# A change to a kernel

A Trainium2 kernel in raw Bass. Each change is traced through the code before it is run; then its result is given, and at the end why.

## The inputs

From the reference program:

~~~python
D_MODEL = 1024
BATCH = 1
SEQ = 4096
DEPTH = 1
N_MEM = 256
D_MIX = D_MODEL
D_GLA = D_MIX // 2
GLA_HEADS = 4
GLA_DK = (D_GLA // 2) // GLA_HEADS
GLA_DV = D_GLA // GLA_HEADS
GLA_RANK = 16
GLA_NORMALIZER = 16.0
CHUNK = 64
D_POOL = D_MIX // 4
POOL_WINDOWS = (2, 4, 8, 16)
POOL_GROUP = D_POOL // len(POOL_WINDOWS)
D_MEM = D_MIX - D_GLA - D_POOL
MEM_HEADS = 4
MEM_DH = D_MEM // MEM_HEADS
EPS = 1e-6
SPLIT_SIZES = (
    GLA_HEADS * GLA_DK,
    GLA_HEADS * GLA_DK,
    D_GLA,
    GLA_RANK,
    D_GLA,
    D_POOL,
    D_POOL,
    D_MEM,
    D_MEM,
)
D_IN = int(sum(SPLIT_SIZES))
SPLIT_IDX = [int(i) for i in np.cumsum(SPLIT_SIZES)[:-1]]
kernel_name = "hybrid_gla_pool_memxattn_block"
_drawn_inputs = setup_inputs
def setup_inputs(seed: int = 0) -> dict:
    key = jax.random.key(seed)
    ks = jax.random.split(key, 14)
    f = jnp.float32
    return {
        "x": jax.random.normal(ks[0], (BATCH, SEQ, D_MODEL), f),
        "mem": jax.random.normal(ks[1], (BATCH, N_MEM, D_MODEL), f),
        "norm_g": 1.0 + 0.02 * jax.random.normal(ks[2], (D_MODEL,), f),
        "w_in": jax.random.normal(ks[3], (D_MODEL, D_IN), f) * D_MODEL ** -0.5,
        "w_gk_up": jax.random.normal(ks[4], (GLA_RANK, GLA_HEADS * GLA_DK), f) * GLA_RANK ** -0.5,
        "b_gk": 0.01 * jax.random.normal(ks[5], (GLA_HEADS * GLA_DK,), f),
        "gla_norm_g": 1.0 + 0.02 * jax.random.normal(ks[6], (GLA_DV,), f),
        "pool_w": jax.random.normal(ks[7], (len(POOL_WINDOWS), POOL_GROUP, POOL_GROUP), f) * POOL_GROUP ** -0.5,
        "pool_scale": 1.0 + 0.02 * jax.random.normal(ks[8], (D_POOL,), f),
        "mem_norm_g": 1.0 + 0.02 * jax.random.normal(ks[9], (D_MODEL,), f),
        "w_mem_kv": jax.random.normal(ks[10], (D_MODEL, 2 * D_MEM), f) * D_MODEL ** -0.5,
        "w_out": jax.random.normal(ks[11], (D_MIX, D_MODEL), f) * D_MIX ** -0.5,
        "final_g": 1.0 + 0.02 * jax.random.normal(ks[12], (D_MODEL,), f),
    }
def setup_inputs(seed=0):
    import zlib
    import numpy as np
    out = dict(_drawn_inputs(seed))
    spreads = {}
    factors = {'norm_g': 3.26,
     'b_gk': 52.401,
     'gla_norm_g': 194.51,
     'pool_scale': 110.64,
     'mem_norm_g': 63.144,
     'final_g': 24.219}
    for name, (base, spread) in spreads.items():
        noise = np.random.default_rng([zlib.crc32(name.encode()), seed]).standard_normal(out[name].shape)
        drawn = base * np.exp(spread * noise) if base else spread * noise
        out[name] = __import__('jax').numpy.asarray(drawn.astype(out[name].dtype))
    for name, factor in factors.items():
        out[name] = (out[name] * factor).astype(out[name].dtype)
    return out
~~~

## The kernel

This version passes the check below. Parts that the changes do not touch are left out, as marked.

~~~python
from contextlib import ExitStack
import numpy as np
import concourse.bass as bass
from concourse import mybir
ALU = mybir.AluOpType
ACT = mybir.ActivationFunctionType
AX = mybir.AxisListType
F32 = mybir.dt.float32
F16 = mybir.dt.float16
I32 = mybir.dt.int32
BF16 = mybir.dt.bfloat16
P = 128
D = 1024
KT = D // P
TB = 256
NT = TB // P
CHUNK = 64
NC = TB // CHUNK
HEADS = 4
DK = 64
DV = 128
RANK = 16
NPAIR = HEADS // 2
NMEM = 256
MT = NMEM // P
# ... lines 26 to 41 left out
O_X, O_XS, O_MIX, O_T, O_U, O_QB = 0, 8192, 24576, 32768, 41216, 43392
O_KD, O_KE, O_V, O_GATE, O_MHL = 47488, 49536, 51584, 55680, 63872
O_KAB, O_ST, O_S, O_Y, O_QM, O_SG, O_TP, O_END = 72064, 76160, 80256, 85376, 89472, 91520, 95616, 103808
QK, GV, UM, GG, PM = range(5)
NPROD = 7
# ... lines 47 to 62 left out
STAGES = 3
# ... lines 64 to 86 left out
def hybrid_block(nc, xt, x, memt, w_qk, w_v, w_qm, w_g, w_p, w_ut, w_gk_up, vecs, pool_w, counts, w_mem, w_out,
                 final_g, out):
    NB = xt.shape[0]
    ctx = ExitStack()
    with ctx:
        def sb(name, shape, dt):
            return ctx.enter_context(nc.sbuf_tensor(name, shape, dt))
        def sem(name):
            return ctx.enter_context(nc.semaphore(name))
        wres = sb("wres", [P, 2 * NPROD, 2 * 4 * 256], F16)
        wv = sb("wv", [P, 2, KT, 512], F16)
        ring = sb("ring", [P, SLOTS, 2 * 4 * 256], F16)
        wlr = sb("wlr", [P, KT, 2 * RANK], F16)
        arena = sb("arena", [P, O_END // 4], F32)
        ident = sb("ident", [P, P], F32)
        ident16 = sb("ident16", [P, P], F16)
# ... lines 103 to 106 left out
        kst = sb("kst", [P, NPAIR, 2, 2, NMEM], F16)
        vm = sb("vm", [P, 2, MT, 256], F16)
# ... lines 109 to 113 left out
        dec = sb("dec", [P, NPAIR, NC], F32)
# ... lines 115 to 125 left out
        def view(off, shape, dt):
            size = int(np.prod(shape)) * (2 if dt in (F16, BF16) else 4)
# ... lines 128 to 137 left out
        gg_d = nc.dram_tensor("gate_parts", (P, NPROD + 1, 2048), F16).ap()
        pm_d = nc.dram_tensor("side_parts", (P, NPROD + 1, 2048), F16).ap()
        fold_d = nc.dram_tensor("fold_parts", (P, KT, 256), F32).ap()
        wo_d = nc.dram_tensor("out_parts", (P, 2, 4, 2, 2, 512), F16).ap()
        xb = view(O_X, [KT, TB], F32)
        xs = view(O_XS, [2, 2, 4, 512], F16)
# ... lines 144 to 155 left out
        phl = [view(O_T + 4096 + 2048 * b, [2, 2, NMEM], F16) for b in range(2)]
        ub = view(O_U, [2, HALO + TB], F32)
        qb = view(O_QB, [NPAIR, 2, TB], F32)
        kd = view(O_KD, [NPAIR, TB], F32)
        ke = view(O_KE, [NPAIR, TB], F32)
# ... lines 161 to 163 left out
        mhl = view(O_MHL, [2, KT, TB], F16)
        pt = view(O_XS + 8192, [NPAIR, 8, TB], F16)
        ket = view(O_KAB, [NT, HEADS, DK], F32)
        sT = view(O_ST, [NT, 2 * NPAIR, P], F32)
        S = view(O_S, [NC + 1, NPAIR, P], F32)
        yb = view(O_Y, [D], F32)
        qst = view(O_QM, [NPAIR, 2, TB], F16)
# ... lines 171 to 180 left out
        rg16 = [wres[:, 8:10, :].rearrange("p s c -> p (s c)"), view(O_TP, [4096], F16)]
# ... lines 182 to 197 left out
        spare = [view(o, [2048], F16) for o in (O_SG, O_KAB, O_V)]
        wot = [ap.rearrange("p (h r c) -> p h r c", h=2, r=2)
               for ap in (spare[1], spare[2], spare[0], fg[:, :].bitcast(F16))]
# ... lines 201 to 237 left out
            return xb[:, 4 * k:4 * k + 4, t * P:(t + 1) * P]
        def x_part(r, b):
            return xs[:, b // 4, r, b % 4, :].rearrange("p (k t) -> p k t", k=4)
        def cut(ap, t):
            return ap[:, :, t * P:(t + 1) * P]
# ... lines 243 to 249 stand in the diff
        def region3(g, name):
            return region(g, name).rearrange("p (j t) -> p j t", j=2)
        def col(n):
            return sca[:, n:n + 1]
        sw, iw, sc_in = sca[:, 0:5], sca[:, 8:13], sca[:, 16:21]
# ... lines 255 to 265 left out
        c_out = {QK: (qtmp, kd), UM: (ub[:, :, HALO:], qtmp), GG: (gate[:, 0:2, :], gate[:, 2:4, :]),
                 PM: (gate[:, 4:6, :], gate[:, 6:8, :])}
        d_vec, d_late, d_up, d_mem, d_wut, d_x, d_res, d_store = (
            sem(n) for n in ("d_vec", "d_late", "d_up", "d_mem", "d_wut", "d_x", "d_res", "d_store"))
        d_slot = [sem(f"d_slot{s}") for s in range(SLOTS)]
# ... lines 271 to 276 stand in the diff
            sem(n) for n in ("built", "ident_ok", "zeroed", "kept", "mem_sq", "mem_sum", "mem_ms", "mem_rs",
                             "mem_n"))
        mem_kv, fold_done, fold_out = (sem(n) for n in ("mem_kv", "fold_done", "fold_out"))
        max_in, w_sq, w_tot, tops, o_sq2 = (sem(n) for n in ("max_in", "w_sq", "w_tot", "tops", "o_sq2"))
        g_ready, w_scaled, kv_scaled, o_scaled = (sem(n) for n in ("g_ready", "w_scaled", "kv_scaled", "o_scaled"))
        hi_vk, lo_vk, hi_o, lo_o, hi_wv, lo_wv, hi_lr, lo_lr = (
            sem(n) for n in ("hi_vk", "lo_vk", "hi_o", "lo_o", "hi_wv", "lo_wv", "hi_lr", "lo_lr"))
        hi_c, lo_c, cb_ok = (sem(n) for n in ("hi_c", "lo_c", "cb_ok"))
        pe_f = {QK: sem("pe_qk"), UM: sem("pe_um"), GG: sem("pe_gg"), PM: sem("pe_pm")}
        cp = {QK: sem("cp_qk"), UM: sem("cp_um"), GG: sem("cp_gg"), PM: sem("cp_pm")}
        ad = {QK: sem("ad_qk"), UM: sem("ad_um"), GG: sem("ad_gg"), PM: sem("ad_pm")}
# ... lines 288 to 294 stand in the diff
            sem(n) for n in ("ket_out", "p_exp", "p_hi", "rb_st", "x_hi", "o_sq", "o_st", "m_hi"))
        z_ok, gk_ok, b_ok, bl_ok, q_ok, dec_ok, kd_ok, ke_ok, pooled, y_add, y_ok = (
            sem(n) for n in ("z_ok", "gk_ok", "b_ok", "bl_ok", "q_ok", "dec_ok", "kd_ok", "ke_ok", "pooled",
                             "y_add", "y_ok"))
        sT_ok, max_ok, nmax_ok, rs_ok, s_ok, pt_out, xn_ok, og_ok, mix_g, mix_m, mix_p, mmax_ok, m_lo = (
            sem(n) for n in ("sT_ok", "max_ok", "nmax_ok", "rs_ok", "s_ok", "pt_out", "xn_ok", "og_ok",
                             "mix_g", "mix_m", "mix_p", "mmax_ok", "m_lo"))
        w_sum, halo_ok, sq_add, p_lo, x_lo, m_all, s_carry, sg_ok = (
            sem(n) for n in ("w_sum", "halo_ok", "sq_add", "p_lo", "x_lo", "m_all", "s_carry", "sg_ok"))
        m_st, sc_ok, cut_ok = (sem(n) for n in ("m_st", "sc_ok", "cut_ok"))
        d_tail = [sem(f"d_tail{t}") for t in range(NT)]
        half_max, y_gain, y_end = (sem(n) for n in ("half_max", "y_gain", "y_end"))
        block = ctx.enter_context(nc.Block())
        def run_blocks(eng, step, tail):
            step(0, True, False, False)
            step(1, False, True, False)
            step(2, False, False, False)
            step(3, False, False, False)
            with eng.Fori(WHOLE, NB - 1) as i:
                step(i, False, False, False)
            step(NB - 1, False, False, True)
            tail(NB)
# ... lines 317 to 331 left out
        def _(sp):
# ... lines 333 to 344 left out
            def gates_in(chunks):
                for c in chunks:
                    to_slot(GG_SLOT[c], gg_d[:, c, :])
            def sides_in(chunks):
                for c in chunks:
                    to_slot(PM_SLOT[c], pm_d[:, c, :])
# ... lines 351 to 358 stand in the diff
                for c in cs:
                    to_slot(WHOLE_SLOT[g][c], dram[:, KEPT[g][c], :])
            def tile_in(k):
                if k >= STAGES:
                    sp.wait_ge(o_sq2, k - STAGES + 1)
                sp.dma_start(stage[k % STAGES], w_out[:, k, :]).then_inc(d_tile[k % STAGES], 16)
            def tile_again(k):
                n = AGAIN_STAGE[k % 4]
                if k >= 4:
                    sp.wait_ge(lo_o, k - 3)
                elif n == STAGES:
                    sp.wait_ge(pe_pv, 1)
# ... lines 371 to 376 stand in the diff
            def made_out(n):
                g, c = MADE[n]
                sp.wait_ge(lo_c, COMBINED + n + 1)
                dram = (gg_d if g == GG else pm_d)[:, c, :].rearrange("p (r k c) -> p r k c", r=2, k=4)
                for r in range(2):
                    sp.dma_start(dram[:, r, :, :], place[n][:, r, :, :]).then_inc(d_new if n else d_new0, 16)
# ... lines 383 to 398 left out
            def step(i, first, second, last):
                if not last:
# ... lines 401 to 404 left out
                else:
                    sp.wait_ge(x_lo, x_base(NB))
                    for t in range(NT):
                        sp.dma_start(yt[t], x[(NB - 1) * TB + t * P:(NB - 1) * TB + (t + 1) * P, :]).then_inc(d_tail[t], 16)
                if first:
                    sp.wait_ge(fold_out, 4)
                    sp.dma_start(fold_d, rum[:, :, 0:256]).then_inc(d_fold, 16)
                    sp.wait_ge(lo_wv, 2)
                    sp.wait_ge(lo_c, LATER[QK] + 4)
                    sp.wait_ge(lo_lr, 1)
                    for n in range(STAGES):
                        tile_in(n)
# ... lines 417 to 428 stand in the diff
                if is_whole(i):
                    if second:
                        for k in range(KT):
                            if k < 4:
                                tile_again(k + 4)
# ... lines 434 to 444 left out
                    sp.wait_ge(pe_f[GG], 3 * i + 3)
                    out_in(((0, 1), (0, 2), (0, 3), (1, 1)))
                    sp.wait_ge(pe_f[PM], 3 * i + 3)
# ... lines 448 to 452 left out
                else:
                    sp.wait_ge(pe_f[GG], 3 * i + 1)
                    sides_in((1, 2, 3))
                    sp.wait_ge(pe_f[GG], 3 * i + 2)
                    sides_in((4, 5, 6))
                    residual(i - 1, 0)
                    sp.wait_ge(pe_f[GG], 3 * i + 3)
                    out_in(((1, 0),))
                    sp.wait_ge(pe_f[PM], 3 * i + 1)
                    out_in(((0, 0), (0, 1), (0, 2)))
                    sp.wait_ge(pe_f[PM], 3 * i + 2)
# ... lines 464 to 469 stand in the diff
                    sp.wait_ge(pe_out, 4 * i - 1)
                    whole_in(GG, gg_d, (0, 1, 2))
                    whole_in(PM, pm_d, (3,))
                    sp.wait_ge(pe_out, 4 * i)
                    whole_in(GG, gg_d, (3,))
                    whole_in(PM, pm_d, (0, 1, 2))
                elif not last:
# ... lines 477 to 481 left out
                store(i - 1, 1)
            def tail(n):
                r = (n - 1) * TB
                sp.wait_ge(y_end, 1)
                sp.dma_start(out[r:r + P, :], yt[0]).then_inc(d_store, 16)
                sp.wait_ge(y_end, 2)
                sp.dma_start(out[r + P:r + TB, 512:], yt[1][:, 512:]).then_inc(d_store, 16)
                sp.wait_ge(d_store, 16 * (NT * n + 1))
            run_blocks(sp, step, tail)
        @block.tensor
        def _(pe):
            def rms_sum(n):
                pe.wait_ge(sq_add, 3 * (n + 1))
                nc.tensor.matmul(bank[3][:, 0:TB], ones[:, :], sq[:, 0, :], start=True, stop=True).then_inc(pe_rb, 1)
            def total(g):
                pe.wait_ge(w_sq, 2 * (g + 1))
                nc.tensor.matmul(all_w[g], ones[:, :], w_top[:, 2 * g:2 * g + 1], start=True, stop=False)
# ... lines 499 to 503 left out
            def memory_kv():
                pe.wait_ge(d_mem, 32)
                pe.wait_ge(mem_n, KT)
                for j in range(2):
                    for k in range(KT):
                        mm = nc.tensor.matmul(bank[6][:, j * NMEM:(j + 1) * NMEM], wmraw[:, k, j * P:(j + 1) * P],
                                              memb[:, k, :], start=k == 0, stop=k == KT - 1)
                mm.then_inc(mem_kv, 1)
                pe.wait_ge(lr_out, 1)
                rms_sum(1)
                for j in range(MT):
                    for k in range(KT):
                        mm = nc.tensor.matmul(bank[7][:, j * 256:(j + 1) * 256], memb[:, k, j * P:(j + 1) * P],
                                              wmraw[:, k, 256:512], start=k == 0, stop=k == KT - 1)
                mm.then_inc(mem_kv, 1)
            def fold_pool():
                pe.wait_ge(d_wut, 16)
                pe.wait_ge(d_up, 32)
                for n in range(KT // 2):
                    if n >= 2:
                        pe.wait_ge(fold_out, n - 1)
                    for k in (2 * n, 2 * n + 1):
                        for g in range(2):
                            mm = nc.tensor.matmul(bank[4 + 2 * (n % 2)][:, (k % 2) * 256 + g * P:(k % 2) * 256 + g * P + P],
                                                  wut[:, k, g * P:(g + 1) * P], pwb[:, g, :], start=True, stop=True)
                    mm.then_inc(fold_done, 1)
# ... lines 530 to 534 left out
            def split(ap, tiles, parts):
                last = (tiles - 1, 2)
                for k in range(tiles):
                    for n, (a, b) in enumerate(((0, 0), (0, 1), (1, 0))):
                        lhs, rhs = parts(k, a, b)
                        mm = nc.tensor.matmul(ap, lhs, rhs, start=k == 0 and n == 0, stop=(k, n) == last)
                return mm
            def whole(i, g, row, b):
                for j in range(2):
                    ap = bank[b][:, j * TB:(j + 1) * TB]
                    for k in range(KT):
# ... lines 546 to 551 left out
                        for n, (p, r) in enumerate(((0, 0), (0, 1), (1, 0))):
                            mm = nc.tensor.matmul(ap, whole_parts[g][c][:, p, k % 4, j * P:(j + 1) * P],
                                                  xs[:, 0, r, q:q + 2, (k % 4) * P:(k % 4 + 1) * P],
                                                  start=k == 0 and n == 0, stop=k == KT - 1 and n == 2)
                mm.then_inc(pe_f[g], 1 + row)
            def product(i, g, c, b, name):
# ... lines 558 to 567 left out
                for j in range(2):
                    ap = region(g, name)[:, j * P:(j + 1) * P]
                    for k in range(4):
                        for n, (p, r) in enumerate(((0, 0), (0, 1), (1, 0))):
                            mm = nc.tensor.matmul(ap, w[:, p, k, j * P:(j + 1) * P], x_part(r, b)[:, k, :],
                                                  start=fresh and j == 0 and k == 0 and n == 0, stop=k == 3 and n == 2,
                                                  skip_group_check=True)
                return mm
            def phase(i, g, n):
# ... lines 577 to 581 left out
                for c, b, name in PHASES[n]:
                    mm = product(i, g, c, b, name)
                mm.then_inc(pe_f[g], 1)
# ... lines 585 to 587 left out
            def out_proj(j, n, arrived=None):
                t, h = n // 2, n % 2
                if n == 0:
                    pe.wait_ge(m_hi, j + 1)
                    pe.wait_ge(m_lo, j + 1)
# ... lines 593 to 599 left out
            def mix_sum(n):
                pe.wait_ge(mmax_ok, n + 1)
# ... lines 602 to 606 left out
            def step(i, first, second, last):
# ... lines 608 to 614 left out
                for r in range(2):
                    for half in range(2):
                        for g in range(4):
# ... lines 618 to 620 left out
                            mm = nc.tensor.matmul(bank[3][32 * g:32 * g + 32, 0:TB], wlr[:, k, :], rhs,
                                                  start=r == 0 and half == 0, stop=r == 1 and half == 1)
                mm.then_inc(pe_lr, 1)
# ... lines 624 to 636 left out
                else:
                    pe.wait_ge(mix_g, 2 * i)
                for j in range(2):
                    mm = nc.tensor.matmul(bank[5][:, j * TB:(j + 1) * TB], up4[:, j * P:(j + 1) * P],
                                          lrs[:, :], start=True, stop=True)
                mm.then_inc(pe_logit, 1)
# ... lines 643 to 668 left out
                elif is_whole(i):
# ... lines 670 to 675 left out
                    pe.wait_ge(mix_m, i)
# ... lines 677 to 691 left out
                else:
                    pe.wait_ge(mix_m, i)
# ... lines 694 to 709 left out
                    if not last:
                        rms_sum(i + 1)
                    pe.wait_ge(ad[QK], 4 * (i + 1))
                    values(0).then_inc(pe_v, 1)
                    values(1).then_inc(pe_v, 1)
                pe.wait_ge(ke_ok, i + 1)
                pe.wait_ge(kd_ok, i + 1)
                pe.wait_ge(q_ok, 2 * (i + 1))
# ... lines 718 to 724 stand in the diff
                        n = t * NPAIR + p
                        mm = nc.tensor.transpose(bank[4][:, n * P:(n + 1) * P], ke[:, p, t * P:(t + 1) * P],
                                                 ident[:, :])
                mm.then_inc(pe_ket, 1)
                for t in range(NT):
                    for p in range(NPAIR):
                        n = t * NPAIR + p
                        for odd in range(2):
                            for h in range(2):
                                r = slice(64 * h, 64 * h + 64)
                                c = slice((2 * t + odd) * CHUNK, (2 * t + odd + 1) * CHUNK)
                                mm = nc.tensor.matmul(bank[6 + h][64 * odd:64 * odd + 64, n * CHUNK:(n + 1) * CHUNK],
                                                      kd[r, p, c], qb[r, p, h, c], start=True, stop=True,
                                                      skip_group_check=True)
                mm.then_inc(pe_sc, 1)
                def mem_scores(n):
                    t, p, b = n // NPAIR, n % NPAIR, 2 + n % 2
                    if n == 0:
                        pe.wait_ge(qm_lo, 2 * (i + 1))
                    if n == 1 and not last:
# ... lines 745 to 747 left out
                    for h in range(2):
                        for r in range(2):
                            mm = nc.tensor.matmul(bank[b][:, h * NMEM:(h + 1) * NMEM], qst[:, p, h, t * P:(t + 1) * P],
                                                  kst[:, p, h, r, :], start=r == 0, stop=r == 1)
                    mm.then_inc(pe_ms, 1)
                def states(t):
                    for p in range(NPAIR):
                        for odd in range(2):
                            for e in range(2):
                                rows, h = slice(64 * odd, 64 * odd + 64), 2 * p + e
                                n = t * NPAIR + p
                                mm = nc.tensor.matmul(bank[5 - odd][64 * e:64 * e + 64, n * DV:(n + 1) * DV],
# ... lines 760 to 775 stand in the diff
                            nc.tensor.matmul(bank[b][:, h * TB + t * P:h * TB + (t + 1) * P],
                                             v[:, t, (2 * p + h) * DV:(2 * p + h + 1) * DV],
                                             sT[:, t, 2 * p + h, :], start=t == 0 and h == 0, stop=False,
                                             skip_group_check=True)
                    o3 = bank[b][:, :].rearrange("p (h t) -> p h t", h=2)
                    for c in range(NC):
                        mm = nc.tensor.matmul(o3[:, :, c * CHUNK:(c + 1) * CHUNK], S[:, c, p, :],
                                              qb[:, p, :, c * CHUNK:(c + 1) * CHUNK], start=False,
                                              stop=c == NC - 1, skip_group_check=True)
                    mm.then_inc(pe_o, 1)
                def head_ms(p):
                    pe.wait_ge(o_sq, 2 * i + p + 1)
                    nc.tensor.matmul(bank[6 + p][:, :], ones[:, :], osq[p], start=True,
                                     stop=True).then_inc(pe_msq, 1)
                def quarter(n):
                    if not first:
                        out_proj(i - 1, n, i)
# ... lines 793 to 798 left out
                quarter(0)
# ... lines 800 to 803 left out
                if first:
                    pe.wait_ge(w_scaled, 5)
                states(0)
                states(1).then_inc(pe_st, 1)
                quarter(1)
# ... lines 809 to 831 stand in the diff
                        for n, (a, b) in enumerate(((0, 0), (0, 1), (1, 0))):
# ... lines 833 to 839 stand in the diff
                    head_ms(0)
# ... lines 841 to 847 stand in the diff
                mix_sum(n - 1)
                for q, b in enumerate((4, 5, 2, 3)):
                    t, h = q // 2, q % 2
                    for k in range(KT):
                        if q == 0 and k % 2 == 0:
                            pe.wait_ge(m_hi, n + k // 2)
                            pe.wait_ge(m_lo, n + k // 2)
                        for j, (p, r) in enumerate(((0, 0), (0, 1), (1, 0))):
                            mm = nc.tensor.matmul(bank[b][:, :], mhl[:, p, k, t * P:(t + 1) * P],
                                                  wo[h][k // 2][:, r, k % 2, :], start=k == 0 and j == 0,
                                                  stop=k == KT - 1 and j == 2)
                    mm.then_inc(pe_out, 1)
            for i in range(NB):
                step(i, i == 0, i == 1, i == NB - 1)
            tail(NB)
        @block.scalar
        def _(act):
# ... lines 865 to 869 left out
            def mem_squares():
                act.wait_ge(d_mem, 32)
                act.wait_ge(xn_ok, 2)
# ... lines 873 to 898 left out
            def x_plain(n):
                if not isinstance(n, int) or n:
                    act.wait_ge(pe_v, 2 * n)
                    act.wait_ge(pe_f[PM], 3 * n)
                for k in range(2):
                    act.wait_ge(xn_ok, 2 * n + k + 1)
# ... lines 905 to 907 left out
            def x_mixed(n, b):
                m = X_READY[b] - 2
                if b == SG3:
                    act.wait_ge(pe_pv, n)
                act.wait_ge(sg_ok, 4 * n - 4 * WHOLE + m)
                nc.scalar.activation(x_part(0, b), sg[(m - 1) % 2], ACT.Copy).then_inc(x_hi, 1)
            def weights_hi(g, chunks):
                act.wait_ge(w_scaled, g + 1)
                for c in chunks:
                    nc.scalar.activation(whole_parts[g][c][:, 0, :, :], block_of(g, c // 2, c % 2), ACT.Copy,
                                         scale=sw[:, g:g + 1]).then_inc(hi_c, 1)
            def made_hi(n):
# ... lines 920 to 925 left out
                if c == 6 and n >= 8:
                    act.wait_ge(pe_f[g], 3 * WHOLE)
                nc.scalar.activation(place[n][:, 0, :, :], made_from(n), ACT.Copy, scale=sw[:, g:g + 1]).then_inc(hi_c, 1)
            def first_row(i, g):
                act.wait_ge(pe_f[g], 3 * i + 1)
# ... lines 931 to 936 left out
            def values_hi():
                act.wait_ge(kv_scaled, 1)
                nc.scalar.activation(vm[:, 0, :, :], vraw, ACT.Copy, scale=s_v).then_inc(hi_vk, 1)
# ... lines 940 to 950 left out
            def tile_square(k):
                act.wait_ge(d_tile[k % STAGES], 16 * (k // STAGES + 1))
                if k:
                    act.wait_ge(o_sq2, k)
                nc.scalar.activation(shadow, stage[k % STAGES], ACT.Square, scale=o_gain[:, k:k + 1],
# ... lines 956 to 965 left out
            def early_copies(i, g):
                act.wait_ge(pe_f[g], 3 * i + 1)
                nc.scalar.activation(tp[LANE[g]][0], region3(g, "a"), ACT.Copy, scale=scale[g][0]).then_inc(cp[g], 1)
                nc.scalar.activation(tp[LANE[g]][1], region3(g, "b"), ACT.Copy, scale=scale[g][1]).then_inc(cp[g], 1)
            def second_copy(i, g):
                act.wait_ge(pe_f[g], 3 * i + 2)
                nc.scalar.activation(tp[LANE[g]][2], region3(g, "a"), ACT.Copy, scale=scale[g][0]).then_inc(cp[g], 1)
            def third_copy(i, g):
                act.wait_ge(pe_f[g], 3 * i + 3)
# ... lines 975 to 997 left out
            def step(i, first, second, last):
                act.wait_ge(pe_lr, i + 1)
                if not first:
                    act.wait_ge(mix_g, 2 * i)
# ... lines 1002 to 1009 left out
                elif is_whole(i):
# ... lines 1011 to 1017 left out
                    act.wait_ge(pe_pv, i)
# ... lines 1019 to 1086 left out
                elif is_whole(i):
# ... lines 1088 to 1096 left out
                    act.wait_ge(mix_m, i)
# ... lines 1098 to 1104 left out
                    act.wait_ge(m_lo, i)
# ... lines 1106 to 1110 left out
                    act.wait_ge(mix_p, i)
# ... lines 1112 to 1131 left out
                else:
# ... lines 1133 to 1139 left out
                    if not last:
                        act.wait_ge(m_lo, i)
# ... lines 1142 to 1149 left out
                    if not last:
# ... lines 1151 to 1168 left out
                def p_exp_of(n):
                    act.wait_ge(max_ok, 4 * i + n + 1)
                    nc.scalar.activation(nm[:, 2 * n:2 * n + 2], mx[:, 2 * n:2 * n + 2], ACT.Copy,
                                         scale=sc_neg).then_inc(nmax_ok, 1)
                    act.wait_ge(nmax_ok, 4 * i + n + 1)
                    if n >= 2:
                        act.wait_ge(p_lo, 4 * i + n - 1)
# ... lines 1176 to 1182 stand in the diff
                                                 accum_out=psum_p[:, 2 * n + h:2 * n + h + 1])
                    a.then_inc(p_exp, 1)
# ... lines 1185 to 1191 stand in the diff
                    a.then_inc(p_hi, 1)
                def raw_gate(n):
                    if first:
                        g = GG if n < 2 else PM
                        act.wait_ge(pe_f[g], 1 + 2 * (n % 2))
# ... lines 1197 to 1210 left out
                elif not last:
# ... lines 1212 to 1227 left out
                for p, b in ((0, 5), (1, 4)):
                    act.wait_ge(pe_o, 2 * i + p + 1)
# ... lines 1230 to 1236 left out
                if not last and not is_whole(i + 1):
                    x_mixed(i + 1, SG3)
                    x_mixed(i + 1, SG1)
                for p in range(NPAIR):
                    act.wait_ge(pe_msq, 2 * i + p + 1)
# ... lines 1242 to 1245 left out
                if not last and not is_whole(i + 1):
                    x_mixed(i + 1, SG2)
                    x_mixed(i + 1, SG4)
            def tail(n):
                act.wait_ge(m_st, 4 * n)
                act.wait_ge(pe_out, 4 * (n - 1))
                for k in range(0, KT, 2):
                    nc.scalar.activation(mhl[:, 0, k:k + 2, :], mixed[:, k:k + 2, :], ACT.Copy, scale=s_m).then_inc(m_hi, 1)
                norm_y(n - 2, 1)
                added, norms = 4 * n, 6 * (n - 1)
                act.wait_ge(y_add, added + 2)
                nc.scalar.activation(junk, yt[0], ACT.Square, accum_out=ysum[:, 0:1]).then_inc(y_nm, 1)
                act.wait_ge(y_nm, norms + 1)
                nc.scalar.activation(yr[:, 1:2], ysum[:, 0:1], ACT.Ln, bias=eps[:, 0:1], scale=1.0 / D).then_inc(y_nm, 1)
                act.wait_ge(y_nm, norms + 2)
                nc.scalar.activation(yr[:, 0:1], yr[:, 1:2], ACT.Exp, scale=-0.5).then_inc(y_nm, 1)
                act.wait_ge(y_add, added + 3)
                act.wait_ge(y_nm, norms + 3)
                nc.scalar.activation(junk[:, 0:512], yt[1][:, 0:512], ACT.Square,
                                     accum_out=last_sum[:, 0:1]).then_inc(y_nm, 1)
                act.wait_ge(y_add, added + 4)
                nc.scalar.activation(junk[:, 512:], yt[1][:, 512:], ACT.Square,
                                     accum_out=last_sum[:, 1:2]).then_inc(y_nm, 1)
                act.wait_ge(y_nm, norms + 5)
                act.wait_ge(y_gain, 1)
                nc.scalar.activation(last_root, last_sum[:, 1:2], ACT.Ln, bias=last_bias, scale=1.0 / D).then_inc(y_nm, 1)
                act.wait_ge(y_nm, norms + 6)
                nc.scalar.activation(last_root, last_root, ACT.Exp, scale=-0.5).then_inc(y_nm, 1)
                act.wait_ge(y_nm, norms + 7)
                act.wait_ge(y_gain, 2)
                nc.scalar.activation(yt[1][:, 0:512], yt[1][:, 0:512], ACT.Copy, scale=last_root).then_inc(y_nm, 1)
                act.wait_ge(y_nm, norms + 8)
                r = (n - 1) * TB + P
                act.dma_start(out[r:r + P, 0:512], yt[1][:, 0:512]).then_inc(d_store, 16)
            run_blocks(act, step, tail)
        @block.vector
        def _(dve):
# ... lines 1283 to 1306 left out
            def weights_lo(g, chunks):
                for c in chunks:
# ... lines 1309 to 1317 left out
            def second_row(i, g):
                dve.wait_ge(pe_f[g], 3 * i + 3)
# ... lines 1320 to 1354 left out
            def normalise(n):
                dve.wait_ge(rb_st, 2 * n + 2)
                for k in range(KT):
                    a = nc.vector.scalar_tensor_tensor(xb[:, k, :], xb[:, k, :], gx[:, k:k + 1], sq[:, 1, :],
                                                       ALU.mult, ALU.mult)
                    if k % (KT // 2) == KT // 2 - 1:
                        a.then_inc(xn_ok, 1)
# ... lines 1362 to 1391 left out
            def mixed_lo(n):
                dve.wait_ge(m_hi, n + 1)
                nc.vector.scalar_tensor_tensor(mhl[:, 1, :, :], mixed, s_m, mhl[:, 0, :, :], ALU.mult,
                                               ALU.subtract).then_inc(m_lo, 1)
# ... lines 1396 to 1408 left out
                dve.wait_ge(y_nm, 6 * j + 3 * t + 3)
                nc.vector.scalar_tensor_tensor(yb, yb, yr[:, 0:1], fg[:, :], ALU.mult, ALU.mult).then_inc(y_ok, 1)
            for n in range(4):
                nc.vector.memset(nm[:, n:n + 1], 0.0).then_inc(y_add, 1)
            def step(i, first, second, last):
# ... lines 1414 to 1420 stand in the diff
                dve.wait_ge(z_ok, 2 * (i + 1))
                if first:
                    weights_scale(GV)
                    values_w_lo(0)
                    second_row(i, QK)
# ... lines 1426 to 1449 left out
                elif is_whole(i):
# ... lines 1451 to 1463 left out
                    dve.wait_ge(pe_msq, 2 * i)
# ... lines 1465 to 1475 left out
                else:
# ... lines 1477 to 1479 left out
                    dve.wait_ge(pe_msq, 2 * i)
# ... lines 1481 to 1485 left out
                else:
                    dve.wait_ge(pe_o, 2 * i)
# ... lines 1488 to 1495 left out
                if first:
# ... lines 1497 to 1519 left out
                    nc.vector.scalar_tensor_tensor(vm[:, 1, :, :], vraw, s_v, vm[:, 0, :, :], ALU.mult,
# ... lines 1521 to 1588 left out
                if not first:
                    queries_lo()
                    if not last:
# ... lines 1592 to 1595 left out
                def masked(h):
# ... lines 1597 to 1605 left out
                    a.then_inc(sT_ok, 1)
                def mem_max(n):
                    dve.wait_ge(pe_ms, 4 * i + n + 1)
                    nc.vector.tensor_reduce(mx[:, 2 * n:2 * n + 2], bank[2 + n % 2][:, :].rearrange("p (h m) -> p h m", h=2),
                                            AX.X, ALU.max).then_inc(max_ok, 1)
                def p_norm(n):
                    dve.wait_ge(p_exp, 4 * i + n + 1)
                    nc.vector.reciprocal(rsum[:, 2 * n:2 * n + 2], psum_p[:, 2 * n:2 * n + 2]).then_inc(rs_ok, 1)
                def p_low(n):
                    dve.wait_ge(p_hi, 4 * i + n + 1)
                    for h in range(2):
                        a = nc.vector.scalar_tensor_tensor(phl[n % 2][:, 1, h, :], pr[n % 2][:, h, :],
                                                           rsum[:, 2 * n + h:2 * n + h + 1], phl[n % 2][:, 0, h, :],
                                                           ALU.mult, ALU.subtract)
                    a.then_inc(p_lo, 1)
                def state(c):
# ... lines 1622 to 1625 left out
                        dve.wait_ge(dec_ok, i + 1)
                    else:
                        dve.wait_ge(s_ok, 4 * i + c)
                    for p in range(NPAIR):
                        n = t * NPAIR + p
                        a = nc.vector.scalar_tensor_tensor(
# ... lines 1632 to 1644 stand in the diff
                    nc.vector.tensor_tensor(osq[p], osq[p], gate[:, 2 * p:2 * p + 2, :], ALU.mult).then_inc(og_ok, 1)
                    dve.wait_ge(og_ok, 2 * i + p + 1)
                    nc.vector.tensor_tensor(mixed[:, 2 * p:2 * p + 2, :], bank[b][:, :].rearrange("p (a t) -> p a t", a=2),
                                            osq[p], ALU.mult).then_inc(mix_g, 1)
                def rows(n):
                    if not first:
# ... lines 1651 to 1663 left out
                    p_norm(1)
                p_low(1)
                rows(0)
                mem_max(2)
                mem_max(3)
                if first:
# ... lines 1670 to 1688 stand in the diff
                    rows(2)
                if first:
                    head(0, 5)
                    head(1, 4)
                dve.wait_ge(gate_out, 2 * (i + 1))
                dve.wait_ge(pooled, 4 * (i + 1))
                nc.vector.tensor_tensor(mixed[:, 4:6, :], ub[:, :, HALO:], gate[:, 4:6, :], ALU.mult).then_inc(mix_p, 1)
                dve.wait_ge(pe_pv, i + 1)
                nc.vector.scalar_tensor_tensor(mixed[:, 6:8, :], bank[2][:, :].rearrange("p (a t) -> p a t", a=2), i_v,
                                               gate[:, 6:8, :], ALU.mult, ALU.mult).then_inc(mix_m, 1)
                if last:
                    dve.wait_ge(mix_p, i + 1)
                    dve.wait_ge(mix_m, i + 1)
# ... lines 1702 to 1708 left out
                dve.wait_ge(mix_p, i + 1)
                dve.wait_ge(mix_m, i + 1)
                dve.wait_ge(mix_g, 2 * (i + 1))
                if last:
# ... lines 1713 to 1715 left out
                    nc.vector.tensor_tensor(mmax[:, 1:2], mmax[:, 2:3], mmax[:, 3:4], ALU.max).then_inc(mmax_ok, 1)
                    rows(2)
                else:
                    nc.vector.tensor_reduce(mmax[:, 1:2], mixed, AX.XY, ALU.max,
                                            apply_absolute_value=True).then_inc(mmax_ok, 1)
                    if not first:
                        norm_rows(i - 1, 1)
            def tail(n):
                mixed_scale(n - 1, sc_last)
                for k in range(0, KT, 2):
                    dve.wait_ge(m_hi, n + k // 2)
                    nc.vector.scalar_tensor_tensor(mhl[:, 1, k:k + 2, :], mixed[:, k:k + 2, :], s_m, mhl[:, 0, k:k + 2, :],
                                                   ALU.mult, ALU.subtract).then_inc(m_lo, 1)
                add_rows(n - 2, 3)
                norm_rows(n - 2, 1)
                dve.wait_ge(sc_ok, n)
                added, norms = 4 * n, 6 * (n - 1)
                for q, b in enumerate((4, 5, 2, 3)):
                    t, c = q // 2, slice(512 * (q % 2), 512 * (q % 2) + 512)
                    if q % 2 == 0:
                        dve.wait_ge(d_tail[t], 16)
                    dve.wait_ge(pe_out, 4 * (n - 1) + q + 1)
                    nc.vector.scalar_tensor_tensor(yt[t][:, c], bank[b][:, :], sc_last, yt[t][:, c], ALU.mult,
                                                   ALU.add).then_inc(y_add, 1)
                    if q == 1:
                        dve.wait_ge(y_add, added + 2)
                        dve.wait_ge(y_nm, norms + 3)
                        nc.vector.scalar_tensor_tensor(yt[0], yt[0], yr[:, 0:1], fg[:, :], ALU.mult,
                                                       ALU.mult).then_inc(y_end, 1)
                    if q == 2:
                        dve.wait_ge(y_nm, norms + 4)
                        nc.vector.tensor_scalar(last_bias, last_sum[:, 0:1], 1.0 / D, EPS, ALU.mult, ALU.add).then_inc(y_gain, 1)
                        nc.vector.tensor_tensor(yt[1][:, 0:512], yt[1][:, 0:512], fg[:, 0:512], ALU.mult).then_inc(y_gain, 1)
                dve.wait_ge(y_add, added + 4)
                dve.wait_ge(y_nm, norms + 7)
                nc.vector.scalar_tensor_tensor(yt[1][:, 512:], yt[1][:, 512:], last_root, fg[:, 512:], ALU.mult,
                                               ALU.mult).then_inc(y_end, 1)
            run_blocks(dve, step, tail)
        @block.gpsimd
        def _(pool):
# ... lines 1756 to 1767 left out
            nc.gpsimd.tensor_copy(ident16[:, :], ident[:, :]).then_inc(built, 1)
# ... lines 1769 to 1784 left out
            def x_begin(n):
                pool.wait_ge(xn_ok, 2 * (n + 1))
# ... lines 1787 to 1844 left out
            def step(i, first, second, last):
                if makes_gates(i):
                    pool.wait_ge(lo_c, COMBINED)
                    combine(GG, range(4))
                    combine(PM, range(4))
                if makes_queries(i):
                    pool.wait_ge(d_raw, 64)
                    combine(QK, range(4))
                if first:
                    pool.wait_ge(x_sq, 2)
                    fold_rows(3)
                elif not second and not last:
                    pool.wait_ge(x_sq, i + 2)
                    fold_rows(3 * (i + 1))
                if makes_queries(i):
                    pool.wait_ge(d_raw, 128)
                    combine(UM, range(4))
                windows(i)
                if not last:
                    x_begin(i + 1)
                    pool.wait_ge(pe_o, 2 * (i + 1))
                    pool.wait_ge(s_ok, 4 * (i + 1))
                    nc.gpsimd.tensor_tensor(idle[:, 2:3], eps[:, 0:1], eps[:, 1:2], ALU.add)
                    nc.gpsimd.tensor_copy(S[:, 0, :, :], S[:, NC, :, :]).then_inc(s_carry, 1)
                    if not is_whole(i + 1):
                        x_end(i + 1)
            run_blocks(pool, step, lambda n: None)
# ... lines 1872 to 1918 left out
~~~

## The check

Each version is built for the chip and then run in the instruction-level simulator with its race detector on. The run must end, and the outputs must be finite and agree with the reference within bounds. A version can fail by a data race, a semaphore race, a deadlock, NaN or inf, wrong values, a read of memory that it has not written, or a refusal by the build. The simulator fills memory that was never written with NaN and refuses most reads of bytes that still belong to an earlier tile.

## Change 1, to the kernel above

~~~diff
--- before.py
+++ after.py
@@ -243,7 +243,6 @@
         bank = [ctx.enter_context(nc.psum_tensor(f"bank{i}", [P, 512], F32)) for i in range(8)]
         kraw = bank[6][:, :].rearrange("p (a b) -> p a b", a=NPAIR)
         vraw = bank[7][:, :].rearrange("p (a b) -> p a b", a=MT)
-        b16 = {i: bank[i][:, :].bitcast(F16) for i in (6, 7)}
         def region(g, name):
             n, c = REGION[name]
             return bank[BANKS[g][n]][:, c:c + 256]
@@ -271,6 +270,7 @@
         d_kept, d_fold, d_fg, d_new, d_new0, d_raw = (
             sem(n) for n in ("d_kept", "d_fold", "d_fg", "d_new", "d_new0", "d_raw"))
         d_tile = [sem(f"d_tile{n}") for n in range(STAGES + 1)]
+        d_turn = sem("d_turn")
         d_wot = [sem(f"d_wot{n}") for n in range(4)]
         d_wqk, d_wv, d_wqm, d_wg, d_wp = (sem(n) for n in ("d_wqk", "d_wv", "d_wqm", "d_wg", "d_wp"))
         built, ident_ok, zeroed, kept, mem_sq, mem_sum, mem_ms, mem_rs, mem_n = (
@@ -288,7 +288,7 @@
         qm_hi, qm_lo = (sem(n) for n in ("qm_hi", "qm_lo"))
         pe_lr, pe_logit, pe_v, pe_out, pe_ket, pe_sc, pe_ms, pe_st, pe_rb = (
             sem(n) for n in ("pe_lr", "pe_logit", "pe_v", "pe_out", "pe_ket", "pe_sc", "pe_ms", "pe_st", "pe_rb"))
-        pe_pt, pe_o, pe_msq, pe_pv = (sem(n) for n in ("pe_pt", "pe_o", "pe_msq", "pe_pv"))
+        pe_o, pe_msq, pe_pv = (sem(n) for n in ("pe_o", "pe_msq", "pe_pv"))
         lr_out, sp_ok, ex_ok, v_out, gate_out, y_nm, x_sq = (
             sem(n) for n in ("lr_out", "sp_ok", "ex_ok", "v_out", "gate_out", "y_nm", "x_sq"))
         ket_out, p_exp, p_hi, rb_st, x_hi, o_sq, o_st, m_hi = (
@@ -351,8 +351,8 @@
             def out_in(pairs):
                 for h, q in pairs:
                     to_slot(WO_SLOT[h][q], wo_d[:, h, q, :, :, :].rearrange("p r k c -> p (r k c)"))
-            def keep_parts(g, dram):
-                for c in range(4):
+            def keep_parts(g, dram, chunks):
+                for c in chunks:
                     sp.wait_ge(lo_c, LATER[g] + c + 1)
                     sp.dma_start(dram[:, KEPT[g][c], :], ring[:, WHOLE_SLOT[g][c], :]).then_inc(d_kept, 16)
             def whole_in(g, dram, cs):
@@ -371,6 +371,12 @@
                 else:
                     sp.wait_ge(o_sq2, AGAIN_AFTER[k])
                 sp.dma_start(stage[n], w_out[:, k, :]).then_inc(d_tile[n], 16)
+            def turn(i, n):
+                t, p = n // NPAIR, n % NPAIR
+                sp.wait_ge(p_hi, 4 * i + n + 1)
+                sp.wait_ge(p_lo, 4 * i + n + 1)
+                sp.dma_start_transpose(out=pt[:, p, :, t * P:(t + 1) * P],
+                                       in_=phl[n % 2].rearrange("p r h m -> p (r h m)")).then_inc(d_turn, 16)
             def tile_out(k):
                 sp.wait_ge(lo_o, k + 1)
                 sp.dma_start(wo_d[:, :, k // 2, :, k % 2, :], wot[k % 4]).then_inc(d_wot[k % 4], 16)
@@ -417,12 +423,17 @@
                     sp.wait_ge(lo_c, LATER[UM] + 4)
                     sp.wait_ge(d_fold, 16)
                     sp.dma_start(rp, w_p).then_inc(d_wp, 16)
-                    keep_parts(GG, gg_d)
+                    keep_parts(GG, gg_d, range(4))
                     for n in range(STAGES, 2 * STAGES):
                         tile_in(n)
-                    keep_parts(PM, pm_d)
-                    for n in range(2 * STAGES, KT):
-                        tile_in(n)
+                    keep_parts(PM, pm_d, (0, 1))
+                    turn(0, 0)
+                    turn(0, 1)
+                    keep_parts(PM, pm_d, (2, 3))
+                    tile_in(2 * STAGES)
+                    turn(0, 2)
+                    turn(0, 3)
+                    tile_in(2 * STAGES + 1)
                     for k in range(4):
                         tile_again(k)
                     return
@@ -464,6 +475,8 @@
                     out_in(((0, 3), (1, 1), (1, 2)))
                     sp.wait_ge(pe_f[PM], 3 * i + 3)
                     out_in(((1, 3),))
+                for n in range(4):
+                    turn(i, n)
                 store(i - 1, 0)
                 residual(i - 1, 1)
                 if second or makes_gates(i):
@@ -718,7 +731,6 @@
                 pe.wait_ge(ad[UM], 4 * (i + 1))
                 if not first:
                     pe.wait_ge(ad[PM], 4 * (i + 1))
-                    pe.wait_ge(pt_out, 4 * i)
                     pe.wait_ge(mix_g, 2 * i)
                 for t in range(NT):
                     for p in range(NPAIR):
@@ -760,16 +772,6 @@
                                                       ket[rows, t, h, :], v[rows, t, h * DV:(h + 1) * DV],
                                                       start=True, stop=True, skip_group_check=True)
                     return mm
-                def turn_p(n, b):
-                    pe.wait_ge(p_hi, 4 * i + n + 1)
-                    pe.wait_ge(p_lo, 4 * i + n + 1)
-                    for h in range(2):
-                        for m in range(MT):
-                            for r in range(2):
-                                j = (h * MT + m) * 2 + r
-                                mm = nc.tensor.transpose(b16[b][:, j * P:(j + 1) * P],
-                                                         phl[n % 2][:, r, h, m * P:(m + 1) * P], ident16[:, :])
-                    mm.then_inc(pe_pt, 1)
                 def head_out(p, b):
                     for t in range(NT):
                         for h in range(2):
@@ -809,23 +811,19 @@
                 if first:
                     pe.wait_ge(cp[GG], 4)
                     whole(i, PM, 0, 0)
-                pe.wait_ge(sT_ok, 2 * i + 1)
-                turn_p(0, 6)
-                pe.wait_ge(sT_ok, 2 * i + 2)
-                turn_p(1, 7)
                 quarter(2)
                 if first:
                     pe.wait_ge(ad[GG], 4)
                     whole(i, PM, 1, 1)
-                pe.wait_ge(pt_out, 4 * i + 1)
-                turn_p(2, 6)
-                pe.wait_ge(pt_out, 4 * i + 2)
-                turn_p(3, 7)
+                pe.wait_ge(sT_ok, 2 * i + 1)
+                pe.wait_ge(sT_ok, 2 * i + 2)
                 pe.wait_ge(s_ok, 4 * i + 3)
                 head_out(0, 5)
                 pe.wait_ge(s_ok, 4 * i + 4)
                 head_out(1, 4)
-                pe.wait_ge(pt_out, 4 * i + 4)
+                if not last:
+                    quarter(3)
+                pe.wait_ge(d_turn, 64 * (i + 1))
                 pe.wait_ge(p_exp, 4 * i + 3)
                 for p in range(NPAIR):
                     for m in range(MT):
@@ -833,7 +831,7 @@
                             for h in range(2):
                                 c = (2 * p + h) * 64
                                 mm = nc.tensor.matmul(bank[2][64 * h:64 * h + 64, p * TB:(p + 1) * TB],
-                                                      vm[:, a, m, c:c + 64], pt[:, p, (h * MT + m) * 2 + b, :],
+                                                      vm[:, a, m, c:c + 64], pt[:, p, (b * 2 + h) * MT + m, :],
                                                       start=m == 0 and n == 0, stop=m == MT - 1 and n == 2)
                 mm.then_inc(pe_pv, 1)
                 if last:
@@ -841,7 +839,6 @@
                     head_ms(1)
                     quarter(3)
                 else:
-                    quarter(3)
                     head_ms(0)
                     head_ms(1)
             def tail(n):
@@ -1176,7 +1173,7 @@
                     else:
                         act.wait_ge(pooled, 4 * (i + 1))
                         if not first:
-                            act.wait_ge(pe_pt, 4 * i)
+                            act.wait_ge(d_turn, 64 * i)
                     for h in range(2):
                         a = nc.scalar.activation(pr[n % 2][:, h, :], bank[2 + n % 2][:, h * 256:(h + 1) * 256], ACT.Exp,
                                                  bias=nm[:, 2 * n + h:2 * n + h + 1], scale=sc_ms,
@@ -1185,7 +1182,7 @@
                 def p_hi_of(n):
                     act.wait_ge(rs_ok, 4 * i + n + 1)
                     if n >= 2:
-                        act.wait_ge(pe_pt, 4 * i + n - 1)
+                        act.wait_ge(d_turn, 16 * (4 * i + n - 1))
                     for h in range(2):
                         a = nc.scalar.activation(phl[n % 2][:, 0, h, :], pr[n % 2][:, h, :], ACT.Copy,
                                                  scale=rsum[:, 2 * n + h:2 * n + h + 1])
@@ -1414,7 +1411,7 @@
                 dve.wait_ge(pe_logit, i + 1)
                 if not first:
                     dve.wait_ge(p_lo, 4 * i)
-                    dve.wait_ge(pe_pt, 4 * i)
+                    dve.wait_ge(d_turn, 64 * i)
                 for j in range(2):
                     nc.vector.tensor_scalar(tm[:, j, :], bank[5][:, j * TB:(j + 1) * TB], b_gk[:, j:j + 1], None,
                                             ALU.add).then_inc(z_ok, 1)
@@ -1632,13 +1629,6 @@
                             S[:, c + 1, p, :], S[:, c, p, :], dec[:, p, c:c + 1],
                             bank[5 - odd][:, n * DV:(n + 1) * DV], ALU.mult, ALU.add)
                     a.then_inc(s_ok, 1)
-                def pt_copy(n, b):
-                    t, p = n // NPAIR, n % NPAIR
-                    dve.wait_ge(pe_pt, 4 * i + n + 1)
-                    if not first:
-                        dve.wait_ge(pe_f[PM], 3 * (i + 1))
-                    nc.vector.tensor_copy(pt[:, p, :, t * P:(t + 1) * P],
-                                          b16[b].rearrange("p (a b) -> p a b", b=P)).then_inc(pt_out, 1)
                 def head(p, b):
                     dve.wait_ge(gate_out, 2 * i + 1)
                     dve.wait_ge(o_st, 4 * i + 2 * p + 2)
@@ -1670,19 +1660,15 @@
                     weights_lo(PM, (2, 3))
                 state(0)
                 state(1)
-                pt_copy(0, 6)
                 p_norm(2)
                 p_norm(3)
                 p_low(2)
                 p_low(3)
                 rows(1)
                 state(2)
-                pt_copy(1, 7)
                 state(3)
-                pt_copy(2, 6)
                 if not first:
                     norm_rows(i - 1, 0)
-                pt_copy(3, 7)
                 if not last:
                     dve.wait_ge(xn_ok, 2 * (i + 2))
                 if not last:
~~~

### Trace

1. Hunks in order.
 - `b16`, the fp16 view of banks 6 and 7, goes.
 - `d_turn` is added, one semaphore; `pe_pt` goes.
 - `keep_parts` takes `chunks`.
 - `turn(i, n)` is new on SP: a DMA transpose from `phl[n % 2]` into `pt[:, p, :, t*P:(t+1)*P]`, +16 on `d_turn`.
 - The first block's SP list interleaves turns with `keep_parts(PM, ...)` and `tile_in`; later blocks issue four turns before `store(i - 1, 0)`.
 - PE loses `pt_out` waits and `turn_p`; `quarter(3)` moves ahead of the memory product when not last; the product waits `d_turn, 64 * (i + 1)` and indexes `(b * 2 + h) * MT + m`.
 - ACT and DVE swap `pe_pt` waits for `d_turn`.
 - DVE loses `pt_copy`.

2. Operands of the transpose. `phl` is `[2, 2, NMEM]` F16, so the input is 128 partitions by 1024 two-byte elements. The output is 128 partitions by 8 by 128, at 256 t bytes inside each 512-byte row. The Trainium skill asks for HWDGE, a 2-byte dtype, an SBUF destination, partitions a multiple of 16 and 32-byte alignment. SP is HWDGE; phl starts at O_T + 4096 + 2048b = 36864 or 38912, and `pt` at 8192 + 8192 = 16384, all multiples of 32. How the builder reads a 3-D `out` is not printed.

3. Index order. Flattening `p r h m` gives column r*512 + h*256 + m, whose 128-wide block is (r*2 + h)*2 + m//128. With r=1, h=0, m tile 1 that is 5. The PE reads `(b * 2 + h) * MT + m` = (1*2+0)*2+1 = 5. The old order was written by `turn_p` as `(h * MT + m) * 2 + r`, and both its writer and reader are gone. The new pair agrees.

4. `pt` overlays bytes 16384 to 24575, the second half of `xs`, which `x_part(r, b)` reads for b of 4 and above. `pt_copy` had held `dve.wait_ge(pe_f[PM], 3 * (i + 1))`. Can a turn overwrite x still being multiplied? For i above 0 both SP arms run `sp.wait_ge(pe_f[PM], 3 * i + 3)` before the new loop. For i = 0 the visible `whole` reads `xs[:, 0, ...]`, the other half. The preceding block's reads of `pt` precede `pe_pv`; PE issues this block's products and memory scores later, and its matmuls complete in order, so `pe_f[PM]` covers them. Overwriting `pt` is closed.

5. PE waits removed. `pt_out, 4 * i` guarded banks 6 and 7 against the copies, which no longer exist. Scores of the next block go to those banks after `mix_g, 2 * i`. `head_ms` writes bank 6 + p after both `sT_ok` waits, which remain. The masked reads are therefore ordered. The moved `quarter(3)` writes a bank fixed in left-out lines of `out_proj`; any wait it makes is also there, so no finding rests on it.

6. SP ordering, first block. `turn(0, 0)` and `turn(0, 1)` need p_hi and p_lo at 2. DVE issues `p_low(1)` before its printed `weights_lo(PM, (2, 3))`, so `keep_parts(PM, (2, 3))` behind the turns can be met later. `tile_in(6)` needs o_sq2 at 4, from tiles already issued. ACT's place for tile squares 6 and 7 is left out. In later blocks DVE's `p_low(3)` precedes `rows(1)` and `norm_rows(i - 1, 0)`, while `store` and `residual(i - 1, 1)` follow the turns on SP; no visible cycle.

7. Now the reuse of `phl`. ACT writes `phl[n % 2][:, 0, ...]` in `p_hi_of(n)`, and for n of 2 and above waits `act.wait_ge(d_turn, 16 * (4 * i + n - 1))`. For i = 0, n = 2 the value is 16, meant to say that turn 0 has finished reading `phl[0]`. For n = 3 it is 32, meant for turn 1. For i = 5, n = 2 it is 16 * 21 = 336; for n = 3, 352.

8. Question: at that wait, can increments other than turn 0's count? SP's second turn waits only `p_hi` at 4i+2 and `p_lo` at 4i+2. `p_hi_of(1)` has no d_turn wait, because n is below 2, and `p_low(1)` waits on `p_hi` alone. Nothing makes `turn(i, 1)` wait for `turn(i, 0)`: no SP wait names `d_turn`. In the first block the two calls are adjacent; in later ones they are adjacent iterations of `for n in range(4)`. If SP reaches the loop after both halves of phl are ready, both are issued back to back. Two transposes are then in flight on one semaphore.

9. Does queue order save the count? The Trainium skill's DMA page says a DMA raises its semaphore by separate increments from up to 16 engines that finish independently, that completion is not FIFO per issuing engine, and that with two DMAs sharing one semaphore a wait for the first can pass on the second's early increments. It asks for one semaphore per in-flight slot. So 16 at block 0 can be, say, ten increments of turn 0 and six of turn 1. ACT would then overwrite `phl[0]` while turn 0 still reads it.

10. Does another wait force turn 0 to finish first? `p_hi_of(2)` also waits `rs_ok` at 4i+3, from `p_norm(2)` after `p_exp`; `p_exp_of(2)` waits `p_lo` at 4i+1. None depends on a transpose landing. The next `d_turn` wait upstream is 64 * i, the former block's total. For n = 3, turn 2 can be issued once p_hi and p_lo reach 4i+3 and adds to the mix behind 32. The totals 64 * i and 64 * (i + 1) are safe, since every DMA counted must finish and the next block's turns need this block's p_hi.

11. Contrast inside the kernel: `d_tile`, `d_slot`, `d_wot` and `d_tail` are one per buffer, and `d_new0` is split from `d_new`. `d_turn` is the one printed addition with partial counts over overlapping DMAs.

12. Weighing. Data order, `pt` overlay and bank reuse close on printed lines. The ambiguous `d_turn` count in `p_hi_of(2)` and `p_hi_of(3)` is met already in block 0 and depends on no hidden line. The resulting overwrite of `phl` is its consequence, so the semaphore fault ranks first. A refusal of the 3-D transpose output is a smaller possibility. The forecast is a semaphore race on `d_turn`.

Verdict before the run: it fails with a semaphore race (chance of passing: 10 in 100).

### Result

The version failed with a semaphore race.

~~~text
SemaphoreRace: Activation (I-15726) waits for semaphore $126 d_turn >= 16, which can be met by SP (I-96) (incremented it to 16) and also by SP (I-99) (incremented it to 32): on hardware the wait may pass after either.
~~~

## Trying a fix

Steps 8 to 10 found this. I-15726 is the ACT wait of `p_hi_of(2)` in block 0; I-96 and I-99 are `turn(0, 0)` and `turn(0, 1)`. The repair needs one semaphore per `phl` buffer, which keeps both turns in flight, with every `d_turn` wait recounted.

~~~diff
--- before.py
+++ after.py
@@ -271,5 +271,5 @@
             sem(n) for n in ("d_kept", "d_fold", "d_fg", "d_new", "d_new0", "d_raw"))
         d_tile = [sem(f"d_tile{n}") for n in range(STAGES + 1)]
-        d_turn = sem("d_turn")
+        d_turn = [sem(f"d_turn{n}") for n in range(2)]
         d_wot = [sem(f"d_wot{n}") for n in range(4)]
         d_wqk, d_wv, d_wqm, d_wg, d_wp = (sem(n) for n in ("d_wqk", "d_wv", "d_wqm", "d_wg", "d_wp"))
@@ -377,5 +377,5 @@
                 sp.wait_ge(p_lo, 4 * i + n + 1)
                 sp.dma_start_transpose(out=pt[:, p, :, t * P:(t + 1) * P],
-                                       in_=phl[n % 2].rearrange("p r h m -> p (r h m)")).then_inc(d_turn, 16)
+                                       in_=phl[n % 2].rearrange("p r h m -> p (r h m)")).then_inc(d_turn[n % 2], 16)
             def tile_out(k):
                 sp.wait_ge(lo_o, k + 1)
@@ -824,5 +824,6 @@
                 if not last:
                     quarter(3)
-                pe.wait_ge(d_turn, 64 * (i + 1))
+                pe.wait_ge(d_turn[0], 32 * (i + 1))
+                pe.wait_ge(d_turn[1], 32 * (i + 1))
                 pe.wait_ge(p_exp, 4 * i + 3)
                 for p in range(NPAIR):
@@ -1174,5 +1175,6 @@
                         act.wait_ge(pooled, 4 * (i + 1))
                         if not first:
-                            act.wait_ge(d_turn, 64 * i)
+                            act.wait_ge(d_turn[0], 32 * i)
+                            act.wait_ge(d_turn[1], 32 * i)
                     for h in range(2):
                         a = nc.scalar.activation(pr[n % 2][:, h, :], bank[2 + n % 2][:, h * 256:(h + 1) * 256], ACT.Exp,
@@ -1183,5 +1185,5 @@
                     act.wait_ge(rs_ok, 4 * i + n + 1)
                     if n >= 2:
-                        act.wait_ge(d_turn, 16 * (4 * i + n - 1))
+                        act.wait_ge(d_turn[n % 2], 16 * (2 * i + 1))
                     for h in range(2):
                         a = nc.scalar.activation(phl[n % 2][:, 0, h, :], pr[n % 2][:, h, :], ACT.Copy,
@@ -1412,5 +1414,6 @@
                 if not first:
                     dve.wait_ge(p_lo, 4 * i)
-                    dve.wait_ge(d_turn, 64 * i)
+                    dve.wait_ge(d_turn[0], 32 * i)
+                    dve.wait_ge(d_turn[1], 32 * i)
                 for j in range(2):
                     nc.vector.tensor_scalar(tm[:, j, :], bank[5][:, j * TB:(j + 1) * TB], b_gk[:, j:j + 1], None,
~~~

Each semaphore takes two turns a block. Turn n + 2 needs `p_hi_of(n + 2)`, which waits for turn n at 32 * i + 16, and the next block's first turns follow ACT's wait for both totals of 32 * i, so no uncounted turn can stand in. One more semaphore is used. A hidden fault may remain: the moved `quarter(3)` and the turns' earlier writes to `pt` rest partly on left-out lines. Chance of passing: 60 in 100.

The patched version passed the check.

The run confirms that one semaphore per `phl` buffer, with all `d_turn` waits recounted, meets the check; it was not run on a chip. The patch cures the fault and gives up nothing of the change: two turns can still be in flight, and ACT and DVE already waited for all four turns of the preceding block. The forecast's doubt about `quarter(3)` and `pt`, resting partly on left-out lines, did not show as a fault.

## Why change 1 failed

The rule is the message's, and the Trainium skill's DMA page agrees: the engines' increments come independently, so two DMAs in flight cannot share a semaphore on which a wait is meant to count only the first. Before the change the same place waited on `pe_pt`, which PE raised in program order, one per `turn_p`, so a partial count named one transpose.

A chip could be harmed: the page reports stale data on trn2 from such sharing, and here ACT could overwrite `phl[0]` under a running transpose. Not run.

The trace in hindsight. The forecast was right. Steps 8 and 9 decided it: both turns in flight, one count, 16 reachable with a mix. Step 7's 336 and 352 recount correctly. Step 10's reason for the totals, "the next block's turns need this block's p_hi", is incomplete: what holds them is ACT's own `act.wait_ge(d_turn, 64 * i)` ahead of the next block's exponentials. The result settles step 2's doubt about the 3-D `out`: this version ran, and the patched version keeps the same operands. Steps 4, 5 and 6 leaned partly on left-out lines for block 0's x reads, the masked reads, `out_proj` and the tile squares; the message does not test them, and the patched version passed with those parts unchanged.

To carry over. When several DMAs that can be in flight together are counted on one semaphore, check whether a wait for a partial count can be filled by the increments of a DMA that it does not count. It cannot where those increments are ordered after the wait, or after the increments that the wait counts. Here one semaphore per reused `phl` buffer gives that order, because the next DMA on each is gated behind the wait. A wait for the total of all the DMAs in flight needs no such split.
